# A change to a kernel

A Trainium2 kernel in Tile. Each change is traced through the code before it is run; then its result is given, and at the end why.

## The inputs

From the reference program:

~~~python
D_MODEL = 1024
BATCH = 1
SEQ = 1024
DEPTH = 4
CTX_LEN = 256
GRID_W = 64
N_MIXERS = 3
WIDTH = D_MODEL
POOL_WINDOWS = (2, 4, 8, 16)
N_POOL_GROUPS = 4
POOL_GROUP = WIDTH // N_POOL_GROUPS
HEAD_DIM = 64
N_HEADS = WIDTH // HEAD_DIM
WIN_ROWS_MAX = 8
WIN_COLS = 16
CONV_WIDTH = 3
EPS = 1e-6
N_POOL_LAYERS = (DEPTH + 2) // 3
N_NA_LAYERS = (DEPTH + 1) // 3
N_CONV_LAYERS = DEPTH // 3
kernel_name = "hybrid_pool_natten_shortconv_dit"
_drawn_inputs = setup_inputs
def setup_inputs(seed: int = 0) -> dict:
    key = jax.random.key(seed)
    ks = jax.random.split(key, 20)
    nrm = jax.random.normal
    d, w = D_MODEL, WIDTH
    return {
        "x": nrm(ks[0], (BATCH, SEQ, d), jnp.float32),
        "c": nrm(ks[1], (BATCH, d), jnp.float32),
        "ctx": nrm(ks[2], (BATCH, CTX_LEN, d), jnp.float32),
        "c_ctx": nrm(ks[3], (d,), jnp.float32),
        "norm_g": 1.0 + 0.02 * nrm(ks[4], (DEPTH, d), jnp.float32),
        "ada_w": 0.5 * d ** -0.5 * nrm(ks[5], (DEPTH, d, 3 * d), jnp.float32),
        "ada_b": 0.01 * nrm(ks[6], (DEPTH, 3 * d), jnp.float32),
        "pool_w_in": d ** -0.5 * nrm(ks[7], (N_POOL_LAYERS, d, 2 * w), jnp.float32),
        "pool_w_grp": POOL_GROUP ** -0.5 * nrm(ks[8], (N_POOL_LAYERS, N_POOL_GROUPS, POOL_GROUP, POOL_GROUP), jnp.float32),
        "pool_scale": 1.0 + 0.1 * nrm(ks[9], (N_POOL_LAYERS, w), jnp.float32),
        "pool_w_out": w ** -0.5 * nrm(ks[10], (N_POOL_LAYERS, w, d), jnp.float32),
        "na_w_in": d ** -0.5 * nrm(ks[11], (N_NA_LAYERS, d, 4 * w), jnp.float32),
        "na_rpb": 0.1 * nrm(ks[12], (N_NA_LAYERS, N_HEADS, 2 * WIN_ROWS_MAX - 1, 2 * WIN_COLS - 1), jnp.float32),
        "na_w_out": w ** -0.5 * nrm(ks[13], (N_NA_LAYERS, w, d), jnp.float32),
        "conv_w_in": d ** -0.5 * nrm(ks[14], (N_CONV_LAYERS, d, 4 * w), jnp.float32),
        "conv_dw": CONV_WIDTH ** -0.5 * nrm(ks[15], (N_CONV_LAYERS, CONV_WIDTH, w), jnp.float32),
        "conv_db": 0.01 * nrm(ks[16], (N_CONV_LAYERS, w), jnp.float32),
        "conv_w_out": w ** -0.5 * nrm(ks[17], (N_CONV_LAYERS, w, d), jnp.float32),
        "final_g": 1.0 + 0.02 * nrm(ks[18], (d,), jnp.float32),
    }
def setup_inputs(seed=0):
    import zlib
    import numpy as np
    out = dict(_drawn_inputs(seed))
    spreads = {}
    factors = {'ctx': 2.981,
     'norm_g': 4.291,
     'ada_b': 3.778,
     'na_rpb': 8.0,
     'conv_db': 64.0,
     'final_g': 8.147}
    for name, (base, spread) in spreads.items():
        noise = np.random.default_rng([zlib.crc32(name.encode()), seed]).standard_normal(out[name].shape)
        drawn = base * np.exp(spread * noise) if base else spread * noise
        out[name] = __import__('jax').numpy.asarray(drawn.astype(out[name].dtype))
    for name, factor in factors.items():
        out[name] = (out[name] * factor).astype(out[name].dtype)
    return out
~~~

## The kernel

This version passes the check below. Parts that the changes do not touch are left out, as marked.

~~~python
import itertools
import numpy as np
import concourse.bacc as bacc
import concourse.bass as bass
import concourse.tile as tile
from concourse import mybir
from concourse.bass_utils import run_bass_kernel_spmd
F32 = mybir.dt.float32
F32R = mybir.dt.float32r
BF16 = mybir.dt.bfloat16
I32 = mybir.dt.int32
AF = mybir.ActivationFunctionType
ALU = mybir.AluOpType
E = mybir.EngineType
P = 128
D = 1024
KT = D // P
SEQ = 1024
CTX = 256
HALF = 512
ROWS = 16
GW = 64
HEADS = 16
HD = 64
CB = 8
NB = GW // CB
DEPTH = 4
EPS = 1e-6
NEG = -1e30
MROWS = ROWS + 3 * CB
V_NG, V_AB, V_PS, V_CW, V_CB, V_FG = 0, 32, 128, 144, 168, 176
V_ALL = 184
class Net:
    def __init__(self, tc, ins, out):
        self.tc, self.nc, self.i, self.out = tc, tc.nc, ins, out
        self.n = 0
    def nm(self, s):
        self.n += 1
        return f"{s}_{self.n}"
    def slot(self, shape, dt=F32):
        return self.pa.tile(shape, dt, tag="a", name=self.nm("a"))
    def small(self, shape, dt=F32, tag="sm", bufs=4):
        return self.pc.tile(shape, dt, tag=tag, name=self.nm(tag), bufs=bufs)
    def bank(self, shape=(P, HALF)):
        return self.pp.tile(list(shape), F32, tag="mm", name=self.nm("mm"), bufs=self.banks)
    def split(self, hi, lo, src, lo_engine=None):
        self.nc.scalar.activation(hi, src, AF.Copy)
        (lo_engine or self.nc.vector).tensor_tensor(lo, src, hi.bitcast(F32), op=ALU.subtract)
    def weight(self, src, c0=0, c1=1024, own=False, raw=None, lo_engine=None):
        nc = self.nc
        if raw is None:
            raw = self.pw.tile([P, 1024], F32, tag="raw", name=self.nm("raw"), bufs=3)
# ... lines 53 to 55 left out
        else:
            hi = self.pw.tile([P, 1024], F32R, tag="whi", name=self.nm("whi"))
            lo = self.pw.tile([P, 1024], F32R, tag="wlo", name=self.nm("wlo"))
# ... lines 59 to 61 left out
    def mm3(self, ps, w, h, ks, begin=True, end=True):
        t = self.nc.tensor
        ks = list(ks)
        for k in ks:
            wh, wl = w(k)
            hh, hl = h(k)
            t.matmul(ps, wh, hh, start=(begin and k == ks[0]), stop=False)
            t.matmul(ps, wh, hl, start=False, stop=False)
            t.matmul(ps, wl, hh, start=False, stop=(end and k == ks[-1]))
    def wk(self, W):
        return lambda k: (W[0][:, k * P:(k + 1) * P], W[1][:, k * P:(k + 1) * P])
    def gemm(self, W, h, ch, ks=range(KT)):
        if ch not in h:
            self.flush()
        ps = self.bank()[:, :(CTX if ch == "c" else HALF)]
        self.mm3(ps, self.wk(W), lambda k: h[ch][k], ks)
        self.tick()
        return ps
    def later(self, delay, fn):
        self.hooks.append([delay, fn])
    def tick(self):
        if self.hooks:
            self.hooks[0][0] -= 1
            if self.hooks[0][0] <= 0:
                self.hooks.pop(0)[1]()
    def flush(self):
        while self.hooks:
            self.hooks.pop(0)[1]()
    def ada_tile(self, l, conds, j, raw=None):
        nc = self.nc
        if raw is None:
            raw = self.pw.tile([P, 1024], F32, tag="raw", name=self.nm("raw"), bufs=3)
            nc.sync.dma_start(raw[:], self.i["ada"][l, j])
        for c in conds:
            junk = self.small([P, 1024], BF16, tag="junk", bufs=1)
            b = V_AB + 24 * l + j
            nc.vector.tensor_tensor_reduce(
                out=junk[:], in0=raw[:], in1=self.sil[c][:], scale=1.0, scalar=self.vec[:, b:b + 1],
                op0=ALU.mult, op1=ALU.add, accum_out=self.AB[l, c][1][:, j:j + 1])
    def gain(self, l, c, k0=0, k1=KT):
        A, m = self.AB[l, c]
        g = V_NG + 8 * l
        self.nc.vector.scalar_tensor_tensor(A[:, k0:k1], m[:, KT + k0:KT + k1], 1.0, self.vec[:, g + k0:g + k1],
                                            op0=ALU.add, op1=ALU.mult)
    def ada_all(self, l, x_parts, c_parts=()):
        for part in (1, 0, 2):
            conds = [c for c, ps in (("x", x_parts), ("c", c_parts)) if part in ps]
            if not conds:
                continue
            for k in range(KT):
                self.ada_tile(l, conds, part * KT + k)
                yield
            if part == 1:
                for c in conds:
                    self.gain(l, c)
        yield
    def background(self, n=None):
        for _ in range(self.bg_rate if n is None else n):
            while self.bg:
                try:
                    next(self.bg[0])
                    break
                except StopIteration:
                    self.bg.pop(0)
    def finish_background(self):
        while self.bg:
            self.background(1)
    def gate(self, l, c="x"):
        return self.AB[l, c][1][:, 2 * KT:3 * KT]
    def sumsq_start(self, n):
        return self.slot([P, 2, HALF]), self.slot([P, 2, HALF]), n
    def sumsq_add(self, st, x, k, engine=None):
        acc, sq, n = st
        nc = self.nc
        if k == 0:
            nc.scalar.activation(acc[:, 0, :n], x, AF.Square)
        elif k == KT - 1:
            nc.scalar.activation(acc[:, 1, :n], x, AF.Square)
        else:
            nc.scalar.activation(sq[:, k % 2, :n], x, AF.Square)
            (engine or nc.gpsimd).tensor_tensor(acc[:, 0, :n], acc[:, 0, :n], sq[:, k % 2, :n], op=ALU.add)
    def rstd_tokens(self, st):
        return self.rstd_chain(self.rstd_sums(st))
    def rstd_sums(self, st):
        acc, _, n = st
        ps = self.bank()
        for j in range(n // P):
            for s in range(2):
                self.nc.tensor.matmul(ps[:, j:j + 1], acc[:, s, j * P:(j + 1) * P], self.ones[:, 0:1], start=s == 0, stop=s == 1)
        return ps, n
    def rstd_chain(self, sums):
        nc = self.nc
        ps, n = sums
# ... lines 155 to 161 left out
        for _ in range(3):
# ... lines 163 to 172 left out
    def rstd_spread(self, dg, n):
        bc = self.bank()
        for j in range(n // P):
            self.nc.tensor.matmul(bc[:, j * P:(j + 1) * P], self.ones[:], dg[:, j, :], start=True, stop=True)
        return bc[:, :n]
    def norm_later(self, xs, st, l, c, n, h, key, delays=(1, 1)):
        got = []
        self.later(delays[0], lambda: got.append(self.rstd_tokens(st)))
        def spread():
            got.append((self.rstd_spread(*got[0]), self.hparts(n)))
        def some(k0):
            rs, dst = got[1]
            for k in range(k0, k0 + 2):
                self.modulate_k(xs[k], rs, l, c, k, *dst[k], n, None, k % 2)
            if k0 + 2 == KT:
                h[key] = dst
# ... lines 189 to 191 left out
    def modulate_k(self, x, rs, l, c, k, hi, lo, n, pool=None, act=False):
        nc = self.nc
        A, m = self.AB[l, c]
        A, B = A[:, k:k + 1], m[:, k:k + 1]
        xh = self.pt.tile([P, HALF], F32, tag="t2", name=self.nm("xh"), bufs=3)[:, :n]
        nc.vector.tensor_tensor(xh, x, rs, op=ALU.mult)
        nc.scalar.activation(hi, xh, AF.Identity, bias=B, scale=A)
        if act:
            nc.scalar.activation(xh, xh, AF.Identity, bias=B, scale=A)
        else:
            nc.vector.tensor_scalar(xh, xh, A, B, op0=ALU.mult, op1=ALU.add)
        (nc.gpsimd if (k % 2 if pool is None else pool) else nc.vector).tensor_tensor(lo, xh, hi.bitcast(F32), op=ALU.subtract)
    def hparts(self, n=HALF):
        r = []
        if n == HALF:
            for k in range(KT):
                t = self.slot([P, 2, HALF], F32R)
                r.append((t[:, 0, :], t[:, 1, :]))
        else:
            for k in range(0, KT, 2):
                t = self.slot([P, 4, n], F32R)
                r += [(t[:, 0, :], t[:, 1, :]), (t[:, 2, :], t[:, 3, :])]
        return r
    def xtiles(self, n=HALF):
        r = []
        s = 1024 // n
        for k in range(0, KT, s):
            t = self.slot([P, s, n])
            r += [t[:, j, :] for j in range(s)]
            self.pair.setdefault(id(r), []).append(t)
        return r
    def stats(self, xs, n, engine=None):
        st = self.sumsq_start(n)
        for k in range(KT):
            self.sumsq_add(st, xs[k], k, engine)
        return st
    def out_proj(self, wsrc, y, l, chunks, xold, spill, order=range(KT), ks={}):
        nc = self.nc
        for ch in chunks:
            n = CTX if ch == "c" else HALF
            xn = self.xtiles(n)
            st = self.sumsq_start(n)
            g = self.gate(l, "c" if ch == "c" else "x")
            use = ks.get(ch, order)
            for k in range(KT):
                W = self.weight(wsrc[k], P * min(use), P * max(use) + P)
                old = xold(ch, k)
                ps = self.gemm(W, y, ch, use)
                nc.vector.scalar_tensor_tensor(xn[k], ps, g[:, k:k + 1], old, op0=ALU.mult, op1=ALU.add)
                if spill is not None and ch != "c":
                    nc.sync.dma_start(spill[k, :, ch * HALF:(ch + 1) * HALF], xn[k])
                self.sumsq_add(st, xn[k], k)
            yield ch, xn, st
    def old_from(self, src):
        def f(ch, k):
            t = self.pt.tile([P, HALF], F32, tag="t2", name=self.nm("xo"), bufs=3)
            if ch == "c":
                self.nc.sync.dma_start(t[:, :CTX], self.i["ctxT"][k])
                return t[:, :CTX]
            self.nc.sync.dma_start(t[:], src[k, :, ch * HALF:(ch + 1) * HALF])
            return t[:]
        return f
    POOL_ORDER = (6, 7, 4, 5, 2, 3, 0, 1)
    def pool_in(self, li, h, chunks, start=None):
        nc = self.nc
        win = self.i["pool_in"][li]
        y, yct, U, Uc, W = {}, {}, {}, {}, {}
        def put(t, ch, ps=None):
            kind, k = t
            if kind == "u" and k not in U:
                U[k] = self.pt.tile([P, 16 + SEQ + 16], F32, tag="U", name=self.nm("U"), bufs=3)
                nc.gpsimd.memset(U[k][:, 0:16], 0.0)
                nc.gpsimd.memset(U[k][:, 16 + SEQ:], 0.0)
            if kind == "g" and k not in y:
                sg = self.slot([P, 2, HALF])
                y[k] = {0: sg[:, 0, :], 1: sg[:, 1, :]}
                if "c" in chunks:
                    if k // 4 not in yct:
                        yct[k // 4] = self.slot([P, 4, CTX])
                    y[k]["c"] = yct[k // 4][:, k % 4, :]
            if kind == "u" and ch == "c":
                Uc[k] = self.pt.tile([P, 16 + CTX + 16], F32, tag="Uc", name=self.nm("Uc"), bufs=2)
                nc.gpsimd.memset(Uc[k][:, 0:16], 0.0)
                nc.gpsimd.memset(Uc[k][:, 16 + CTX:], 0.0)
            if ps is None:
                ps = self.gemm(W[t], h, ch)
            if kind == "g":
                nc.scalar.activation(y[k][ch], ps, AF.Silu)
            elif ch == "c":
                nc.scalar.activation(Uc[k][:, 16:16 + CTX], ps, AF.Copy)
            else:
                nc.scalar.activation(U[k][:, 16 + ch * HALF:16 + (ch + 1) * HALF], ps, AF.Copy)
        def weight(t, own=False):
            if t not in W:
                W[t] = self.weight(win[t[1] + (KT if t[0] == "g" else 0)], own=own)
        def mix(gi, ch, Wg):
            w = 2 << gi
            ks = (2 * gi, 2 * gi + 1)
            n = CTX if ch == "c" else HALF
            t0 = 0 if ch == "c" else ch * HALF
            if ch == "c":
                dt = self.slot([P, 4, CTX], F32R)
                dp = [(dt[:, 0, :], dt[:, 1, :]), (dt[:, 2, :], dt[:, 3, :])]
            else:
                dp = []
                for j in range(2):
                    dt = self.slot([P, 2, HALF], F32R)
                    dp.append((dt[:, 0, :], dt[:, 1, :]))
            for j, k in enumerate(ks):
                u = Uc[k] if ch == "c" else U[k]
                length = n + w
                prev, off = u, 16 + t0 - w // 2
                step = 1
                while step < w:
                    length -= step
                    s = self.pt.tile([P, HALF + 16], F32, tag="S", name=self.nm("S"), bufs=2)
                    nc.gpsimd.tensor_tensor(s[:, :length], prev[:, off:off + length],
                                            prev[:, off + step:off + step + length], op=ALU.add)
                    prev, off = s, 0
                    step *= 2
                e, m = 16 * gi, w // 2 - 1
                if ch in (0, "c"):
                    nc.vector.tensor_tensor(prev[:, 0:m + 1], prev[:, 0:m + 1], self.edge[:, e:e + m + 1], op=ALU.mult)
                if ch in (1, "c") and m:
                    nc.vector.tensor_tensor(prev[:, n - m:n], prev[:, n - m:n], self.edge[:, e + 8:e + 8 + m], op=ALU.mult)
                d = self.pt.tile([P, HALF], F32, tag="t2", name=self.nm("d"), bufs=3)[:, :n]
                nc.vector.scalar_tensor_tensor(d, prev[:, :n], 1.0 / w, u[:, 16 + t0:16 + t0 + n],
                                               op0=ALU.mult, op1=ALU.subtract)
                self.split(dp[j][0], dp[j][1], d)
            def products():
                for j, k in enumerate(ks):
                    ps = self.bank()[:, :n]
                    self.mm3(ps, lambda kk: tuple(x[:, (2 * j + kk) * P:(2 * j + kk + 1) * P] for x in Wg),
                             lambda kk: dp[kk], range(2))
                    nc.vector.scalar_tensor_tensor(y[k][ch], ps, self.vec[:, V_PS + 8 * li + k:V_PS + 8 * li + k + 1],
                                                   y[k][ch], op0=ALU.mult, op1=ALU.mult)
            return products
        tiles = lambda gi: [("u", 2 * gi), ("u", 2 * gi + 1), ("g", 2 * gi), ("g", 2 * gi + 1)]
        todo = [t for gi in (3, 2, 1, 0) for t in tiles(gi)]
        if start is not None:
            head = self.FIRST
            with self.tc.manual_schedule(engines={E.DVE, E.Activation, E.Pool, E.SP}):
                start(put, W)
        else:
            head = todo[:4]
            for t in head:
                weight(t, True)
        for ch in (chunks if start is None else chunks[2:]):
            for t in head[3:] + head[:3]:
                put(t, ch)
        mixes = []
        for t in todo:
            kind, k = t
            if t not in head:
                weight(t)
                self.bg_rate = 3
                for ch in chunks:
                    put(t, ch)
            if kind == "u" and k % 2 == 0 and t not in head:
                while mixes:
                    mixes.pop(0)()
            if kind == "u" and k % 2 == 1:
                Wg = self.weight(self.i["pool_grp"][li, k // 2], 0, 512)
                mixes += [mix(k // 2, ch, Wg) for ch in chunks]
        while mixes:
            mixes.pop(0)()
        return y
    def run(self):
        tc, nc = self.tc, self.nc
        self.bg, self.bg_rate, self.hooks, self.pair, self.heads, self.qs = [], 2, [], {}, {}, {}
        with tc.tile_pool(name="pc", bufs=1) as self.pc, \
                tc.tile_pool(name="pw", bufs=3) as self.pw, \
                tc.tile_pool(name="pa", bufs=34) as self.pa, \
                tc.tile_pool(name="dr", bufs=1, space=bass.MemoryType.DRAM) as self.dr:
            self.scratch()
            with tc.manual_schedule(engines={E.PE}):
                self.banks = 8
                with tc.tile_pool(name="pp", bufs=1, space=bass.MemoryType.PSUM) as self.pp:
                    with tc.tile_pool(name="pt", bufs=2) as self.pt:
# ... lines 371 to 376 left out
                with tc.tile_pool(name="pt2", bufs=1) as self.pt, \
                        tc.tile_pool(name="pp2", bufs=1, space=bass.MemoryType.PSUM) as self.pp:
# ... lines 379 to 383 left out
                with tc.tile_pool(name="pp3", bufs=1, space=bass.MemoryType.PSUM) as self.pp, \
                        tc.tile_pool(name="pt3", bufs=2) as self.pt:
                    self.rest(y)
    def consts(self):
# ... lines 388 to 393 left out
        self.ones = self.pc.tile([P, P], F32, name="ones")
        nc.vector.memset(self.ones[:], 1.0)
        self.vec = self.pc.tile([P, V_ALL], F32, name="vec")
        self.ident = self.pc.tile([P, P], F32, name="ident")
        self.edge = self.pc.tile([P, 64], F32, name="edge")
        nc.sync.dma_start(self.vec[:], i["vecs"])
        nc.sync.dma_start(self.ident[:], i["ident"])
        for l, c in ((0, "x"), (0, "c"), (1, "x"), (1, "c"), (2, "x"), (3, "x")):
            self.AB[l, c] = (self.pc.tile([P, KT], F32, name=f"A{l}{c}"), self.pc.tile([P, 3 * KT], F32, name=f"M{l}{c}"))
    def load_pair(self, xs, src, k, off):
        n = HALF
        self.nc.sync.dma_start(self.pair[id(xs)][k // 2][:], src[k:k + 2, :, off:off + n].rearrange("k p n -> p k n"))
    def sil_row(self, r, c):
        t = self.pc.tile([P, D], F32, name=f"sil_{c}") if c == "x" else self.slot([P, D])
        self.nc.sync.dma_start(t[:], self.i["cc"][r])
        self.nc.scalar.activation(t[:], t[:], AF.Silu)
        self.sil[c] = t
    def scratch(self):
        d = self.dr
        self.x1 = d.tile([KT, P, SEQ], F32, name="x1")
        self.x2 = d.tile([KT, P, SEQ], F32, name="x2")
        self.x3 = d.tile([KT, P, SEQ], F32, name="x3")
        self.dq = [d.tile([2, HD, SEQ], F32R, name=f"dq{h}") for h in range(HEADS)]
        self.dk = [d.tile([2, HD, SEQ], F32R, name=f"dk{h}") for h in range(HEADS)]
        self.dkc = [d.tile([2, HD, CTX], F32R, name=f"dkc{h}") for h in range(HEADS)]
        self.dv = [d.tile([NB + 2, P, P], F32R, name=f"dv{h}") for h in range(HEADS)]
        self.dg = [d.tile([P, SEQ], F32, name=f"dgate{h}") for h in range(HEADS // 2)]
        self.dy = [d.tile([P, SEQ], F32, name=f"dy{h}") for h in range(HEADS // 2)]
        self.dmask = d.tile([2, MROWS, SEQ], F32R, name="dmask")
    def load_x(self, src, n, off=0):
        xs = self.xtiles(n)
        for k in range(KT):
            self.nc.sync.dma_start(xs[k], src[k, :, off:off + n])
        return xs
    FIRST = (("u", 6), ("u", 7), ("g", 6), ("g", 7), ("g", 4), ("g", 5))
# ... lines 429 to 445 left out
        for ch, xn, st in self.out_proj(i["pool_out"][0], yp, 0, (0, 1, "c"), self.old_from(i["xP"]), self.x1, self.POOL_ORDER):
# ... lines 447 to 449 left out
    def start(self, h, put, W):
        nc, i = self.nc, self.i
        win = i["pool_in"][0]
        tiles = self.FIRST
# ... lines 454 to 456 left out
        def fetch(k, w=True):
            if w and k < len(tiles):
                t = tiles[k]
                wraw[t] = self.slot([P, 1024])
                nc.sync.dma_start(wraw[t][:], win[t[1] + (KT if t[0] == "g" else 0)])
            for part in (1, 0):
                raws[part, k] = self.slot([P, 1024])
                nc.sync.dma_start(raws[part, k][:], i["ada"][0, part * KT + k])
        def ada(c, k):
            for part in (1, 0):
                self.ada_tile(0, [c], part * KT + k, raws.pop((part, k), None))
            self.gain(0, c, k, k + 1)
        def spread(dg):
            t = self.slot([P, HALF])
            nc.scalar.activation(t[:, :dg[1]], self.rstd_spread(*dg), AF.Copy)
            return t[:, :dg[1]]
        def split_weight(k):
            W[tiles[k]] = self.weight(None, own=k < 3, raw=wraw[tiles[k]], lo_engine=nc.gpsimd)
        for k in range(3):
            fetch(k)
        st = self.stats(x0, HALF, nc.vector)
        split_weight(0)
        dg = self.rstd_tokens(st)
        ada("x", 0)
        rs = spread(dg)
        h[0] = self.hparts()
        done = {t: 0 for t in tiles}
        ps = {}
        def products(k):
            for t in tiles[:k + 1]:
                if t not in ps:
                    ps[t] = self.bank()
                self.mm3(ps[t], self.wk(W[t]), lambda q: h[0][q], range(done[t], k + 1), begin=done[t] == 0, end=k == KT - 1)
                done[t] = k + 1
        def step0(k):
            self.modulate_k(x0[k], rs, 0, "x", k, *h[0][k], HALF, True, True)
            if k + 1 < len(tiles):
                split_weight(k + 1)
            if k + 3 < KT:
                fetch(k + 3)
            if k + 1 < KT:
                ada("x", k + 1)
# ... lines 499 to 517 left out
        self.sil_row(1, "c")
        xc = self.load_x(i["ctxT"], CTX)
        stc = self.sumsq_start(CTX)
        nc.sync.dma_start(self.edge[:], i["edge"])
        h[1] = []
        def step1(k):
            t = self.slot([P, 2, HALF], F32R)
            h[1].append((t[:, 0, :], t[:, 1, :]))
            self.modulate_k(x1[k], rs1, 0, "x", k, *h[1][k], HALF, True, True)
            for q in (2 * k, 2 * k + 1):
                if q < KT:
                    self.sumsq_add(stc, xc[q], q)
        def fetch_c(k):
            raws[1, k] = self.slot([P, 1024]) if k < 6 else self.pw.tile([P, 1024], F32, tag="raw", name=self.nm("raw"), bufs=3)
            raws[0, k] = self.pw.tile([P, 1024], F32, tag="raw", name=self.nm("raw"), bufs=3)
            for part in (1, 0):
                nc.sync.dma_start(raws[part, k][:], i["ada"][0, part * KT + k])
        def stepc(k):
            self.modulate_k(xc[k], rsc, 0, "c", k, *h["c"][k], CTX, k < 6 and k % 2, k < 6 and k % 2)
        fetch_c(0)
        step1(0)
        step1(1)
        for t in tiles:
            put(t, 0, ps0[t])
        ps = {t: self.bank() for t in tiles}
        for k in range(KT):
            if k + 1 < KT:
# ... lines 545 to 550 left out
            if k == 5:
                h["c"] = self.hparts(CTX)
                rsc = spread(dg)
            if k >= 6:
                for q in (range(6) if k == 6 else (6, 7)):
                    stepc(q)
            for t in tiles:
                self.mm3(ps[t], self.wk(W[t]), lambda q: h[1][q], (k,), begin=k == 0, end=k == KT - 1)
            if k == 2:
                sums = self.rstd_sums(stc)
        for t in tiles:
            put(t, 1, ps[t])
        for r in range(2):
            a = self.slot([P, SEQ])
            b = self.slot([P, SEQ], F32R)
            nc.sync.dma_start(a[:MROWS, :], i["mask"][r])
            nc.scalar.activation(b[:MROWS, :], a[:MROWS, :], AF.Copy)
            nc.sync.dma_start(self.dmask[r].bitcast(F32), b[:MROWS, :].bitcast(F32))
    def store_kq(self, part, hp, ch, ps):
        nc = self.nc
        n = CTX if ch == "c" else HALF
        t = self.slot([P, 2, HALF], F32R)
        if part == "k":
            nc.scalar.activation(t[:, 0, :n], ps, AF.Copy)
            nc.vector.tensor_tensor(t[:, 1, :n], ps, t[:, 0, :n].bitcast(F32), op=ALU.subtract)
        else:
            nc.scalar.activation(t[:, 0, :n], ps, AF.Copy, scale=HD ** -0.5)
            nc.vector.scalar_tensor_tensor(t[:, 1, :n], ps, HD ** -0.5, t[:, 0, :n].bitcast(F32),
                                           op0=ALU.mult, op1=ALU.subtract)
        for a in range(2):
            if ch == "c":
                d = self.dkc[2 * hp + a][:]
            else:
                d = (self.dk if part == "k" else self.dq)[2 * hp + a][:, :, ch * HALF:(ch + 1) * HALF]
            nc.sync.dma_start(d.rearrange("s d t -> d s t").bitcast(F32), t[a * HD:(a + 1) * HD, :, :n].bitcast(F32))
    def kq_steps(self, pairs, h, early=None):
        src = {"k": KT, "q": 0, "g": 3 * KT}
        items = []
        gates = [hp for hp in range(KT) if hp not in self.GATES]
        for hp in pairs:
            items += [("k", hp, 0), ("k", hp, 1), ("k", hp, "c"), ("q", hp, 0), ("q", hp, 1)]
            if early is not None and hp < pairs[-1] and len(gates) > 2:
                g = gates.pop(0)
                items += [("g", g, 0), ("g", g, 1)]
        if early is not None:
            items += [("g", g, ch) for ch in (0, 1) for g in gates]
        W = {}
        for n, (part, hp, ch) in enumerate(items):
            for p, q, _ in items[n:n + 3]:
                if (p, q) not in W:
                    W[p, q] = self.weight(self.i["na_in"][src[p] + q])
            ps = self.bank()[:, :CTX if ch == "c" else HALF]
            for k in range(KT):
                self.mm3(ps, self.wk(W[part, hp]), lambda q: h[ch][q], (k,), begin=k == 0, end=k == KT - 1)
                if k == KT - 1:
                    if part == "g":
                        self.store_gate(hp, ch, ps)
                    else:
                        self.store_kq(part, hp, ch, ps)
                if early is not None and n >= len(items) - 2:
                    next(early, None)
                yield
    def na_first(self, h):
        nc, i = self.nc, self.i
        def v_block(Wv, q, c):
            if c < NB:
                if c // 4 not in h:
                    self.flush()
                hs = lambda k: tuple(t[:, (c % 4) * P:(c % 4 + 1) * P] for t in h[c // 4][k])
            else:
                if "c" not in h:
                    self.flush()
                hs = lambda k: tuple(t[:, (c - NB) * P:(c - NB + 1) * P] for t in h["c"][k])
            ps = self.bank()[:, :256]
            self.mm3(ps, hs, lambda k: tuple(Wv[k // 4][s][:, (k % 4) * 256:(k % 4 + 1) * 256] for s in range(2)), range(KT))
            t = self.slot([P, 4, 2, HD], F32R)
            pv = ps.rearrange("p (a d) -> p a d", a=4)
            nc.scalar.activation(t[:, :, 0, :], pv, AF.Copy)
            nc.vector.tensor_tensor(t[:, :, 1, :], pv, t[:, :, 0, :].bitcast(F32), op=ALU.subtract)
            for a in range(4):
                nc.sync.dma_start(self.dv[4 * q + a][c].bitcast(F32),
                                  t[:, a].rearrange("p s d -> p (s d)").bitcast(F32))
        Wv = {}
        for q, cs in ((0, (0, 1, 2, 3)), (1, (0, 1, 2, 3)), (0, (4, 5, 6, 7)), (1, (4, 5, 6, 7)), (0, (8, 9)), (1, (8, 9)),
                      (2, range(NB + 2)), (3, range(NB + 2))):
            if q not in Wv:
                Wv[q] = [self.weight(i["na_v"][q, s], own=q == 1) for s in range(2)]
            for n, c in enumerate(cs):
                v_block(Wv[q], q, c)
                if n % 2:
                    self.tick()
        for _ in self.kq_steps((0,), h):
            pass
        for hp in self.GATES:
            if hp == 2:
                self.load_keys(0)
                self.load_queries(0, 0)
            W = self.weight(i["na_in"][3 * KT + hp])
            t = self.slot([P, SEQ])
            for ch in (0, 1):
                nc.scalar.activation(t[:, ch * HALF:(ch + 1) * HALF], self.gemm(W, h, ch), AF.Silu)
            nc.sync.dma_start(self.dg[hp][:], t[:])
    GATES = range(4)
    RATE = 1.55
    EARLY = range(6)
    def store_gate(self, hp, ch, ps):
        nc = self.nc
        t = self.slot([P, HALF])
        nc.scalar.activation(t[:], ps, AF.Exp, scale=-1.0)
        nc.vector.tensor_scalar(t[:], t[:], 1.0, None, op0=ALU.add)
        nc.vector.reciprocal(t[:], t[:])
        nc.vector.tensor_tensor(t[:], ps, t[:], op=ALU.mult)
        nc.sync.dma_start(self.dg[hp][:, ch * HALF:(ch + 1) * HALF], t[:])
    def y_rows(self, y, p):
        t = self.slot([P, 2, HALF], F32R)
        src = y.rearrange("p (b r c) -> p r b c", b=NB, r=ROWS)[:, 8 * p:8 * p + 8]
        hi, lo = t[:, 0, :], t[:, 1, :]
        self.split(hi.rearrange("p (r b c) -> p r b c", r=8, b=NB), lo.rearrange("p (r b c) -> p r b c", r=8, b=NB), src)
        return hi, lo
    def y_load(self, k):
        t = self.slot([P, SEQ])
        self.nc.sync.dma_start(t[:], self.dy[k][:])
        return t
    def x1_rows(self, ch, k, engine=None):
        t = self.slot([P, SEQ])
        self.nc.sync.dma_start(t[:], self.x1[k])
        o = self.slot([P, HALF])
        dst = o.rearrange("p (r b c) -> p r b c", r=8, b=NB)
        src = t.rearrange("p (b r c) -> p r b c", b=NB, r=ROWS)[:, 8 * ch:8 * ch + 8]
        if engine is self.nc.scalar:
            engine.activation(dst, src, AF.Copy)
        else:
            self.nc.gpsimd.tensor_copy(dst, src)
        return o[:]
    def out_ahead(self):
# ... lines 686 to 689 left out
        self.W0 = self.wout(0)
        yield
        yield
        yield
        for k in self.EARLY:
            yield
            self.yp0.append(self.y_rows(self.ys[k], 0))
            yield
    def out_steps(self):
        nc = self.nc
        self.share = self.xtiles()
        W = {0: self.W0}
        for n in range(KT):
# ... lines 703 to 706 left out
            for k in self.EARLY:
                if n == 1:
                    self.yp1.append(self.y_rows(self.ys[k], 1))
                self.mm3(ps[:], self.wk(W[n]), lambda q: self.yp0[q], (k,), begin=k == self.EARLY[0], end=k == self.EARLY[-1])
                if k == self.EARLY[-1]:
                    nc.vector.scalar_tensor_tensor(self.share[n], ps[:], self.gate(1)[:, n:n + 1], old, op0=ALU.mult, op1=ALU.add)
                yield
    def load_keys(self, h):
        ld = lambda d, s: self.nc.sync.dma_start(d.bitcast(F32), s.bitcast(F32))
        KA, KB = (self.slot([P, SEQ], F32R) for _ in range(2))
        KC = self.slot([P, 1024], F32R)
        V = self.slot([P, NB, P], F32R)
        ld(KA[0:HD], self.dk[h][0])
        ld(KA[HD:P], self.dk[h][0])
        ld(KC[0:HD, 0:CTX], self.dkc[h][0])
        ld(KC[HD:P, 0:CTX], self.dkc[h][0])
        ld(KB[0:HD], self.dk[h][1])
        ld(KB[HD:HD + MROWS], self.dmask[1])
        ld(KC[0:HD, CTX:2 * CTX], self.dkc[h][1])
        ld(V[:], self.dv[h][0:NB].rearrange("c p d -> p c d"))
        ld(KC[:, 512:768].rearrange("p (c d) -> p c d", c=2), self.dv[h][NB:NB + 2].rearrange("c p d -> p c d"))
        self.heads[h] = (KA, KB, KC, V)
    def load_queries(self, h, f):
        ld = lambda d, s: self.nc.sync.dma_start(d.bitcast(F32), s.bitcast(F32))
        Q = self.slot([P, 2, HALF], F32R)
        s = slice(f * HALF, (f + 1) * HALF)
        ld(Q[:, 0, :], self.dq[h][:, :, s].rearrange("s d t -> (s d) t"))
        ld(Q[0:HD, 1, :], self.dq[h][0, :, s])
        ld(Q[HD:HD + MROWS, 1, :], self.dmask[0, :, s])
        self.qs[h, f] = Q
    def na_attend(self, hx):
        nc, i = self.nc, self.i
        hi = self.pt.tile([P, 6, 256], F32R, name="pthi")
        lo = self.pt.tile([P, 6, 256], F32R, name="ptlo")
        for t in (hi, lo):
            nc.gpsimd.memset(t[:, 0, P:2 * P].bitcast(F32), 0.0)
            nc.gpsimd.memset(t[:, 5, 0:P].bitcast(F32), 0.0)
        KK = HD + MROWS
        heads, qs, pairs, tiles = {}, {}, {}, {}
        ys = {}
        def load(h):
            if h not in self.heads:
                self.load_keys(h)
            bias = self.pt.tile([P, 384], F32, tag="bias", name=self.nm("bias"), bufs=2)
            nc.sync.dma_start(bias[:], i["bias"][h])
            heads[h] = self.heads.pop(h) + (bias,)
        def load_q(h, f):
            if (h, f) not in self.qs:
                self.load_queries(h, f)
            qs[h, f] = self.qs.pop((h, f))
        def span(b):
            kb0, kb1 = max(b - 1, 0), min(b + 1, NB - 1)
            return kb0, kb1, (kb1 - kb0 + 1) * P
        def logits(n):
            h, b = divmod(n, NB)
            if n == 0:
                load(0)
                load_q(0, 0)
            if b == 1:
                load_q(h, 1)
            if b == 4 and h + 1 < HEADS:
                load(h + 1)
            if b == 5 and h + 1 < HEADS:
                load_q(h + 1, 0)
            Q = qs[h, b // 4]
            KA, KB, KC, V, bias = heads[h]
            kb0, kb1, L = span(b)
            S = self.pp.tile([P, 384], F32, tag="S", name=self.nm("S"), bufs=2)
            SC = self.pp.tile([P, CTX], F32, tag="SC", name=self.nm("SC"), bufs=1)
            q0 = slice((b % 4) * P, (b % 4 + 1) * P)
            k0 = slice(kb0 * P, kb0 * P + L)
            nc.tensor.matmul(S[:, 0:L], Q[:, 0, q0], KA[:, k0], start=True, stop=False)
            nc.tensor.matmul(S[:, 0:L], Q[0:KK, 1, q0], KB[0:KK, k0], start=False, stop=True)
            nc.tensor.matmul(SC[:], Q[:, 0, q0], KC[:, 0:CTX], start=True, stop=False)
            nc.tensor.matmul(SC[:], Q[0:HD, 1, q0], KC[0:HD, CTX:2 * CTX], start=False, stop=True)
            tiles[n] = (S, SC)
        def maximum(n):
            h, b = divmod(n, NB)
            bias = heads[h][4]
            S, SC = tiles[n]
            kb0, kb1, L = span(b)
            off = (kb0 - b + 1) * P
            lg = self.pt.tile([P, 640], F32, tag="lg", name=self.nm("lg"), bufs=1)
            mx = self.small([P, 2], tag="mx", bufs=6)
            nc.vector.tensor_scalar(lg[:, L:L + CTX], SC[:], 1.0, None, op0=ALU.mult, op1=ALU.max,
                                    accum_out=mx[:, 1:2])
            nc.vector.tensor_tensor_reduce(
                out=lg[:, 0:L], in0=S[:, 0:L], in1=bias[:, off:off + L], scale=1.0, scalar=-3e38,
                op0=ALU.add, op1=ALU.max, accum_out=mx[:, 0:1])
            nm = self.small([P, 1], tag="nmx", bufs=6)
            nc.vector.tensor_scalar(nm[:], mx[:, 0:1], mx[:, 1:2], -1.0, op0=ALU.max, op1=ALU.mult)
            tiles[n] = (lg, nm)
        def exponent(n):
            lg, nm = tiles[n]
            L = span(n % NB)[2]
            pr = self.pt.tile([P, 640], F32, tag="pr", name=self.nm("pr"), bufs=3)
            sm = self.small([P, 1], tag="ssum", bufs=6)
            nc.scalar.activation(pr[:, :L + CTX], lg[:, :L + CTX], AF.Exp, bias=nm[:], scale=1.0, accum_out=sm[:])
            tiles[n] = (pr, sm)
        def normalise(n):
            h, b = divmod(n, NB)
            pr, sm = tiles[n]
            L = span(b)[2] + CTX
            rs = self.small([P, 1], tag="rsum", bufs=6)
            nc.vector.reciprocal(rs[:], sm[:])
            nc.gpsimd.tensor_scalar(pr[:, :L], pr[:, :L], rs[:], 1.0, op0=ALU.mult, op1=ALU.mult)
        def transpose(n):
            h, b = divmod(n, NB)
            mp, qi = divmod(b, 2)
            pr, _ = tiles[n]
            kb0, kb1, L = span(b)
            loc = [(kb, (kb - kb0) * P) for kb in range(kb0, kb1 + 1)]
            cx = [("c", L), ("c", L + P)]
            order = [x for x in loc if x[0] <= 2 * mp + 1] + cx + [x for x in loc if x[0] > 2 * mp + 1]
            s0 = order[0][0] - (2 * mp - 1)
            nch = len(order)
            T = self.pp.tile([P, 1024], F32, tag="T", name=self.nm("T"), bufs=1)
            for s, (_, o) in enumerate(order):
                nc.tensor.transpose(T[:, s * P:(s + 1) * P], pr[:, o:o + P], self.ident[:])
            tv = T[:, :nch * P].rearrange("p (s q) -> p s q", s=nch)
            hv = hi[:, s0:s0 + nch, qi * P:(qi + 1) * P]
            lv = lo[:, s0:s0 + nch, qi * P:(qi + 1) * P]
            nc.scalar.activation(hv, tv, AF.Copy)
            tiles[n] = (lv, tv, hv)
        def remainder(n):
            lv, tv, hv = tiles.pop(n)
            nc.vector.tensor_tensor(lv, tv, hv.bitcast(F32), op=ALU.subtract)
        def values(m):
            h, mp = divmod(m, 4)
            hp, a = divmod(h, 2)
            KC, V = heads[h][2:4]
            if a == 0 and mp == 0:
                pairs[hp] = self.slot([P, SEQ])
            O = pairs[hp]
            ops = self.pp.tile([P, 256], F32, tag="O", name=self.nm("O"), bufs=1)
            seq = [3, 4] + [s for s in (0, 1, 2, 5) if 0 <= (2 * mp - 1 + s if s < 5 else 2 * mp + 2) < NB]
            for n, s in enumerate(seq):
                if s in (3, 4):
                    v = KC[:, 512 + (s - 3) * P:512 + (s - 2) * P]
                else:
                    v = V[:, 2 * mp - 1 + s if s < 5 else 2 * mp + 2, :]
                nc.tensor.matmul(ops[:], v, hi[:, s, :], start=(n == 0), stop=False)
                nc.tensor.matmul(ops[:], v, lo[:, s, :], start=False, stop=(n == len(seq) - 1))
            tt = self.small([P, 256], tag="junk", bufs=1)
            own, oth = slice(a * HD, (a + 1) * HD), slice((1 - a) * HD, (2 - a) * HD)
            nc.scalar.activation(tt[own, :], ops[oth, :], AF.Copy)
            nc.vector.tensor_tensor(O[own, mp * 256:(mp + 1) * 256], ops[own, :], tt[own, :], op=ALU.add)
            if mp == 3 and a == 1:
                sg = self.slot([P, SEQ])
                nc.sync.dma_start(sg[:], self.dg[hp][:])
                nc.gpsimd.tensor_tensor(O[:], O[:], sg[:], op=ALU.mult)
                if hp < KT - 2:
                    nc.sync.dma_start(self.dy[hp][:], O[:])
                else:
                    ys[hp] = O
        N = HEADS * NB
        def at(f, n):
            if 0 <= n < N:
                f(n)
        dense = itertools.chain(self.kq_steps(range(1, KT), hx, self.out_ahead()), self.out_steps())
        due = 16.0
        rate = self.RATE
        self.bg_rate = 0
        def fill(x):
            nonlocal due
            due += x
            while due >= 1:
                due -= 1
                next(dense, None)
        for n in range(-3, N + 4):
            at(normalise, n + 1)
# ... lines 878 to 889 left out
    def rest(self, ys):
        nc, i = self.nc, self.i
        late = [k for k in range(KT) if k not in self.EARLY]
        yp = {0: dict(enumerate(self.yp0)), 1: dict(enumerate(self.yp1))}
        for p in (0, 1):
            for k in late:
                yp[p][k] = self.y_rows(ys[k], p)
        def old1(ch, k):
            return self.share[k] if ch == 0 else self.x1_rows(ch, k)
        h = {}
        for ch, xn, st in self.out_proj(i["na_out"], yp, 1, (0, 1), old1, self.x2, late + list(self.EARLY), {0: late}):
            self.norm_later(xn, st, 2, "x", HALF, h, ch)
        self.bg = [self.ada_all(3, (0, 1, 2))]
        y = self.conv_in(h)
        self.finish_background()
        h = {}
        for ch, xn, st in self.out_proj(i["conv_out"], y, 2, (0, 1), self.old_from(self.x2), self.x3):
            self.norm_later(xn, st, 3, "x", HALF, h, ch)
        y32 = self.pool_in(1, h, (0, 1))
        yp = {0: self.hparts(), 1: self.hparts()}
        for ch in (0, 1):
            for k in self.POOL_ORDER:
                self.split(yp[ch][k][0], yp[ch][k][1], y32[k][ch])
        def finish(xn, ch, rs):
            for k in range(KT):
                o = self.pt.tile([P, HALF], F32, tag="t2", name=self.nm("xh"), bufs=3)
                nc.vector.scalar_tensor_tensor(o[:], xn[k], self.vec[:, V_FG + k:V_FG + k + 1], rs, op0=ALU.mult, op1=ALU.mult)
                nc.sync.dma_start(self.out[k, :, ch * HALF:(ch + 1) * HALF], o[:])
        for ch, xn, st in self.out_proj(i["pool_out"][1], yp, 3, (0, 1), self.old_from(self.x3), None, self.POOL_ORDER):
            got = []
            self.later(1, lambda st=st, got=got: got.append(self.rstd_tokens(st)))
            self.later(1, lambda xn=xn, ch=ch, got=got: finish(xn, ch, self.rstd_spread(*got[0])))
        self.flush()
    def conv_in(self, h):
        nc, i = self.nc, self.i
        yp = {0: [], 1: []}
        for k in range(KT):
            z = self.pt.tile([P, SEQ + 2], F32, tag="U", name=self.nm("z"), bufs=3)
            nc.gpsimd.memset(z[:, 0:1], 0.0)
            nc.gpsimd.memset(z[:, SEQ + 1:SEQ + 2], 0.0)
            W = {q: self.weight(i["conv_in"][q * KT + k], own=k == 0) for q in ((1, 2, 3, 0) if k == 0 else (1, 2, 3))}
            cg, sg = self.slot([P, SEQ]), self.slot([P, SEQ])
            bg = {}
            def put(q, ch):
                s = slice(ch * HALF, (ch + 1) * HALF)
                ps = self.gemm(W[q], h, ch)
                if q == 0:
                    bg[ch] = ps
                elif q == 1:
                    nc.scalar.activation(cg[:, s], ps, AF.Copy)
                elif q == 2:
                    nc.vector.tensor_tensor(z[:, 1 + ch * HALF:1 + (ch + 1) * HALF], ps, cg[:, s], op=ALU.mult)
                else:
                    nc.scalar.activation(sg[:, s], ps, AF.Silu)
# ... lines 944 to 967 left out
def _edges():
    e = np.ones((P, 4, 16), np.float32)
    for gi in range(4):
        w = 2 << gi
        for t in range(w // 2):
            e[:, gi, t] = w / (t + w // 2)
        for j in range(w // 2 - 1):
            e[:, gi, 8 + j] = w / ((w // 2 - 1 - j) + w // 2)
    return e.reshape(P, 64)
# ... lines 977 to 984 left out
        lo = min(max(q - 4, 0), ROWS - 8)
# ... lines 986 to 998 left out
def _ntiles(w, cols=P):
    k, n = w.shape
    return np.ascontiguousarray(w.reshape(k // P, P, n // cols, cols).transpose(2, 1, 0, 3)).reshape(n // cols, P, -1)
def _feat(a):
    f = a.reshape(-1, P)
    return np.ascontiguousarray(f.T)
def _blocks(xT):
    k = xT.shape[0]
    return np.ascontiguousarray(xT.reshape(k, P, ROWS, NB, CB).transpose(0, 1, 3, 2, 4)).reshape(k, P, SEQ)
def _bias(rpb):
    pad = np.zeros((HEADS, 31, 31), np.float32)
    pad[:, 8:23] = rpb
    r, c = np.divmod(np.arange(P), CB)
    dr = r[None, :] - r[:, None] + 15
    o = []
    for dl in (-1, 0, 1):
        dc = CB * dl + c[None, :] - c[:, None] + 15
        o.append(pad[:, dr, dc])
    return np.ascontiguousarray(np.concatenate(o, axis=2))
def kernel(x, c, ctx, c_ctx, norm_g, ada_w, ada_b, pool_w_in, pool_w_grp, pool_scale, pool_w_out,
           na_w_in, na_rpb, na_w_out, conv_w_in, conv_dw, conv_db, conv_w_out, final_g):
    A = lambda t: np.asarray(t)
# ... lines 1021 to 1045 left out
    ins = {k: nc.dram_tensor(f"in_{k}", v.shape, mybir.dt.from_np(v.dtype), kind="ExternalInput").ap()
           for k, v in arrays.items()}
    out = nc.dram_tensor("out_x", (KT, P, SEQ), F32, kind="ExternalOutput").ap()
# ... lines 1049 to 1054 left out
~~~

## The check

Each version is built for the chip and then run in the instruction-level simulator with its race detector on. The run must end, and the outputs must be finite and agree with the reference within bounds. A version can fail by a data race, a semaphore race, a deadlock, NaN or inf, wrong values, a read of memory that it has not written, or a refusal by the build. The simulator fills memory that was never written with NaN and refuses most reads of bytes that still belong to an earlier tile. Tile gives a tile its slot at its first write; tiles of one tag take their slots in the order in which the code first writes them, while other ready work may be reordered; a deadlock over slots is found when the kernel is built.

## Change 1, to the kernel above

~~~diff
--- before.py
+++ after.py
@@ -304,7 +304,7 @@
                 step = 1
                 while step < w:
                     length -= step
-                    s = self.pt.tile([P, HALF + 16], F32, tag="S", name=self.nm("S"), bufs=2)
+                    s = self.pt.tile([P, HALF + 16], F32, tag="S", name=self.nm("S"), bufs=1)
                     nc.gpsimd.tensor_tensor(s[:, :length], prev[:, off:off + length],
                                             prev[:, off + step:off + step + length], op=ALU.add)
                     prev, off = s, 0
@@ -572,9 +572,11 @@
         t = self.slot([P, 2, HALF], F32R)
         if part == "k":
             nc.scalar.activation(t[:, 0, :n], ps, AF.Copy)
+            yield 1
             nc.vector.tensor_tensor(t[:, 1, :n], ps, t[:, 0, :n].bitcast(F32), op=ALU.subtract)
         else:
             nc.scalar.activation(t[:, 0, :n], ps, AF.Copy, scale=HD ** -0.5)
+            yield 1
             nc.vector.scalar_tensor_tensor(t[:, 1, :n], ps, HD ** -0.5, t[:, 0, :n].bitcast(F32),
                                            op0=ALU.mult, op1=ALU.subtract)
         for a in range(2):
@@ -583,6 +585,7 @@
             else:
                 d = (self.dk if part == "k" else self.dq)[2 * hp + a][:, :, ch * HALF:(ch + 1) * HALF]
             nc.sync.dma_start(d.rearrange("s d t -> d s t").bitcast(F32), t[a * HD:(a + 1) * HD, :, :n].bitcast(F32))
+        yield
     def kq_steps(self, pairs, h, early=None):
         src = {"k": KT, "q": 0, "g": 3 * KT}
         items = []
@@ -594,7 +597,7 @@
                 items += [("g", g, 0), ("g", g, 1)]
         if early is not None:
             items += [("g", g, ch) for ch in (0, 1) for g in gates]
-        W = {}
+        W, store = {}, []
         for n, (part, hp, ch) in enumerate(items):
             for p, q, _ in items[n:n + 3]:
                 if (p, q) not in W:
@@ -603,13 +606,15 @@
             for k in range(KT):
                 self.mm3(ps, self.wk(W[part, hp]), lambda q: h[ch][q], (k,), begin=k == 0, end=k == KT - 1)
                 if k == KT - 1:
-                    if part == "g":
-                        self.store_gate(hp, ch, ps)
-                    else:
-                        self.store_kq(part, hp, ch, ps)
+                    store.append(self.store_gate(hp, ch, ps) if part == "g" else self.store_kq(part, hp, ch, ps))
+                elif store and next(store[0], 0) is None:
+                    store.pop(0)
                 if early is not None and n >= len(items) - 2:
                     next(early, None)
                 yield
+        for st in store:
+            for _ in st:
+                pass
     def na_first(self, h):
         nc, i = self.nc, self.i
         def v_block(Wv, q, c):
@@ -650,17 +655,19 @@
             for ch in (0, 1):
                 nc.scalar.activation(t[:, ch * HALF:(ch + 1) * HALF], self.gemm(W, h, ch), AF.Silu)
             nc.sync.dma_start(self.dg[hp][:], t[:])
-    GATES = range(4)
-    RATE = 1.55
+    GATES = range(8)
+    RATE = 1.25
     EARLY = range(6)
     def store_gate(self, hp, ch, ps):
         nc = self.nc
         t = self.slot([P, HALF])
         nc.scalar.activation(t[:], ps, AF.Exp, scale=-1.0)
+        yield 1
         nc.vector.tensor_scalar(t[:], t[:], 1.0, None, op0=ALU.add)
         nc.vector.reciprocal(t[:], t[:])
         nc.vector.tensor_tensor(t[:], ps, t[:], op=ALU.mult)
         nc.sync.dma_start(self.dg[hp][:, ch * HALF:(ch + 1) * HALF], t[:])
+        yield
     def y_rows(self, y, p):
         t = self.slot([P, 2, HALF], F32R)
         src = y.rearrange("p (b r c) -> p r b c", b=NB, r=ROWS)[:, 8 * p:8 * p + 8]
@@ -771,7 +778,7 @@
             Q = qs[h, b // 4]
             KA, KB, KC, V, bias = heads[h]
             kb0, kb1, L = span(b)
-            S = self.pp.tile([P, 384], F32, tag="S", name=self.nm("S"), bufs=2)
+            S = self.pp.tile([P, 384], F32, tag="S", name=self.nm("S"), bufs=1)
             SC = self.pp.tile([P, CTX], F32, tag="SC", name=self.nm("SC"), bufs=1)
             q0 = slice((b % 4) * P, (b % 4 + 1) * P)
             k0 = slice(kb0 * P, kb0 * P + L)
@@ -787,21 +794,19 @@
             kb0, kb1, L = span(b)
             off = (kb0 - b + 1) * P
             lg = self.pt.tile([P, 640], F32, tag="lg", name=self.nm("lg"), bufs=1)
-            mx = self.small([P, 2], tag="mx", bufs=6)
-            nc.vector.tensor_scalar(lg[:, L:L + CTX], SC[:], 1.0, None, op0=ALU.mult, op1=ALU.max,
-                                    accum_out=mx[:, 1:2])
+            mc = self.small([P, 1], tag="mx", bufs=6)
+            nc.vector.tensor_scalar(lg[:, L:L + CTX], SC[:], -1.0, None, op0=ALU.mult, op1=ALU.min, accum_out=mc[:])
+            nm = self.small([P, 1], tag="nmx", bufs=6)
             nc.vector.tensor_tensor_reduce(
-                out=lg[:, 0:L], in0=S[:, 0:L], in1=bias[:, off:off + L], scale=1.0, scalar=-3e38,
-                op0=ALU.add, op1=ALU.max, accum_out=mx[:, 0:1])
-            nm = self.small([P, 1], tag="nmx", bufs=6)
-            nc.vector.tensor_scalar(nm[:], mx[:, 0:1], mx[:, 1:2], -1.0, op0=ALU.max, op1=ALU.mult)
+                out=lg[:, 0:L], in0=S[:, 0:L], in1=bias[:, off:off + L], scale=-1.0, scalar=mc[:],
+                op0=ALU.add, op1=ALU.min, accum_out=nm[:])
             tiles[n] = (lg, nm)
         def exponent(n):
             lg, nm = tiles[n]
             L = span(n % NB)[2]
             pr = self.pt.tile([P, 640], F32, tag="pr", name=self.nm("pr"), bufs=3)
             sm = self.small([P, 1], tag="ssum", bufs=6)
-            nc.scalar.activation(pr[:, :L + CTX], lg[:, :L + CTX], AF.Exp, bias=nm[:], scale=1.0, accum_out=sm[:])
+            nc.scalar.activation(pr[:, :L + CTX], lg[:, :L + CTX], AF.Exp, bias=nm[:], scale=-1.0, accum_out=sm[:])
             tiles[n] = (pr, sm)
         def normalise(n):
             h, b = divmod(n, NB)
~~~

### Trace

**Step 1. The diff, hunk by hunk.**
- `mix`: SBUF tag "S" in `self.pt`, [P, 528] F32, goes from `bufs=2` to `bufs=1`.
- `store_kq` becomes a generator: `yield 1` after the ScalarE copy, a bare `yield` after the DMAs.
- `kq_steps`: a `store` list holds the generators, advanced on k = 0..6 of later items and drained at the end. It affects "mm" bank lifetimes and tag "a".
- `GATES = range(8)`, `RATE = 1.25`.
- `store_gate` becomes a generator too.
- `logits`: PSUM tag "S" goes from `bufs=2` to `bufs=1`.
- `maximum`: `mc` [P, 1] under tag "mx"; signs flipped, `min` in place of `max`, `scalar=mc[:]`, and the result goes straight to `nm`.
- `exponent`: `scale=-1.0`.

**Step 2. The prefix-sum tiles in `mix`.** The loop is

`s = self.pt.tile([P, HALF + 16], F32, tag="S", ..., bufs=1)`
`nc.gpsimd.tensor_tensor(s[:, :length], prev[:, off:off + length], prev[:, off + step:off + step + length], op=ALU.add)`
`prev, off = s, 0`

`todo` begins with gi = 3, so the first groups mixed have w = 16. Take ch = 0, n = 512, u = U[6]:
- Trip step=1: length = 528 - 1 = 527, off = 16 + 0 - 8 = 8. Tile s1 is written from U[6]. It takes the only slot.
- Trip step=2: length = 525. Tile s2 is first written by an add whose two inputs are s1[0:525] and s1[2:527].
- Trips step=4 and step=8: length 521 and 513, with s3 reading s2 and s4 reading s3.

Question: can s2 get a slot? A tile gets its slot at its first write, which is the step=2 add. With one slot, s1 must be released first. A release depends on all accessors of the tile, and the last accessor of s1 is this same step=2 add. The add waits for a slot, the slot waits for the release of s1, and the release waits for the add. That is a cycle of one instruction.

Could s2 simply reuse the bytes in place? The code asks for a new tile by a new `tile()` call, and `s` is not `prev`. Two live tiles of one tag need two slots. With `bufs=2` the count was exact: s3 took s1's slot after the step=2 add, and s4 took s2's.

Does any schedule avoid it? The cycle contains no other instruction, so reordering ready work cannot break it. Only gi = 0 (w = 2, a single trip) would pass. Groups 3, 2 and 1 all need at least two trips.

**Step 3. Is `mix` reached?** `pool_in` appends `mix(k // 2, ch, Wg)` for every odd "u" tile, with `mix` called immediately and only `products` deferred. The printed `rest` calls `self.pool_in(1, h, (0, 1))`, so even without relying on the left-out layer-0 lines the loop is traced with gi = 3. The finding holds on printed lines.

**Step 4. `store_kq` and `kq_steps`.** Item n appends its generator at k = 7. In item n+1, k = 0 runs the ScalarE copy and gets 1, so it is not popped. At k = 1 the subtract and DMAs run, `None` comes back and `pop(0)` follows. At k = 2..6 the list is empty. The bank of item n is thus read after the k = 0 and k = 1 products of item n+1, which needs two "mm" banks. The value of `self.banks` in that phase is left out and nothing is concluded from it.

Is dk[0] stored before `load_keys(0)`? `kq_steps((0,), h)` is exhausted by the `for`, so its closing drain has run, and the loads at hp == 2 come afterwards. For the later pairs the final item's drain comes after its last `yield`; `itertools.chain` reaches it before `out_steps`. Whether each pair's keys precede their load depends partly on the left-out main loop.

**Step 5. `GATES = range(8)`.** `gates` becomes empty, so no "g" item is made and the range(8) loop writes every `self.dg[hp]`, hp 0..7, before attention reads it. The `for g in gates` comprehension yields nothing. `store_gate` is left unused.

**Step 6. PSUM tag "S" with one buffer.** Does it add a cycle? S and SC are both written in `logits(n)` and both last read in `maximum(n)`. SC already has `bufs=1`, so PE already waited for the SC read of `maximum(n-1)`. The S read is the next VectorE operation there, needing `mc`, `bias`, the `lg` tile the SC read already obtained, and a slot for `nm`, whose tag "nmx" has `bufs=6`. No later matmul feeds it. This one closes; it costs overlap only.

**Step 7. Softmax signs.** `mc` is min(-SC), an accumulator output read as a pointer scalar by the next VectorE instruction. The Trainium skill's VectorE page warns that such a read is stale without a semaphore, but this is a tracked tile dependency and Tile emits the wait. If `scale` applies to the sum, lg = -(S + bias), nm = -max, and exp(-lg + nm) is the wanted value. If it applied to `in0` alone, the bias sign would be wrong. The printed calls with scale 1.0 do not decide between these, so it is a possible second fault (F). The instruction takes one S operand in PSUM and one bias in SBUF, which respects the limit of one PSUM tensor input, and `scalar` as a [P, 1] tile is already used in `ada_tile`.

**Step 8. Weighing.** The `mix` cycle is certain on every schedule and is found at build, before any value is computed. The scale order and the unseen bank count are only possibilities and would be met later. The forecast is that the build reports a deadlock over the single "S" slot in the pool's window sums, at the step=2 add of a group with w of 4 or more.

Verdict before the run: it deadlocks (chance of passing: 2 in 100).

### Result

The version deadlocked.

~~~text
DeadlockException: Deadlock detected!
Tile Uc_258_1349 (needed by I-1350, InstMemset from kernel.py::274) is waiting for a slot of tag 'Uc' of pool 'pt' (bufs=2); all of that tag's slots are held by Uc_209_1113, Uc_211_1142.
Tile U_278_1450 (needed by I-1451, InstMemset from kernel.py::263) is waiting for a slot of tag 'U' of pool 'pt' (bufs=3); all of that tag's slots are held by U_122_662, U_123_666, U_255_1294.
Tile S_220_1207 (needed by I-1208, InstTensorTensor from kernel.py::308) is waiting for a slot of tag 'S' of pool 'pt' (bufs=1); all of that tag's slots are held by S_219_1205.
Tile whi_325_1633 (needed by I-1635, InstActivation from kernel.py::47) is waiting for a slot of tag 'whi' of pool 'pw' (bufs=3); all of that tag's slots are held by whi_215_1199, whi_267_1428, whi_284_1536.
Tile raw_364_1895 (needed by I-1896, InstDMACopy from kernel.py::94) is waiting for a slot of tag 'raw' of pool 'pw' (bufs=3); all of that tag's slots are held by raw_324_1631, raw_344_1781, raw_361_1889.
If the tiles on a line above must be live at the same time, raise bufs= for their tag or give some of them another tag.
  line 1054, in kernel: with tile.TileContext(nc) as tc:
~~~

## Trying a fix

Step 2 found this fault: `S_220_1207` wants the one "S" slot of `pt` for I-1208, and `S_219_1205`, which that add reads, holds it. The waits for "Uc", "U", "whi" and "raw" are likely queued behind it. The ladder needs two slots.

~~~diff
--- before.py
+++ after.py
@@ -305,5 +305,5 @@
                 while step < w:
                     length -= step
-                    s = self.pt.tile([P, HALF + 16], F32, tag="S", name=self.nm("S"), bufs=1)
+                    s = self.pt.tile([P, HALF + 16], F32, tag="S", name=self.nm("S"), bufs=2)
                     nc.gpsimd.tensor_tensor(s[:, :length], prev[:, off:off + length],
                                             prev[:, off + step:off + step + length], op=ALU.add)
~~~

Two slots let each add write one tile while reading the other, as in the passing kernel, and bring back only that kernel's space. What the deadlock hid remains untested: whether `scale=-1.0` multiplies the sum of `S` and `bias`, whether rate 1.25 traces every store before its load, and the bank count. Keys of pair hp need about 40*hp steps; the pace depends on the left-out loop but looks matched. Chance of passing: 80 in 100.

The patched version passed the check.

The run confirms that the second slot clears the deadlock and that the rest of the change passes with it; the patched version was not run on a chip. It cures the fault and gives up only the change's `bufs=1` in `mix`. The forecast's remark that the pace "looks matched" guessed at the left-out loop; the pass shows no failure there, not which margin is left. The try's 40*hp steps count whole pairs from pair 1 on. The keys are the first three of a pair's five items, so the last key store of pair hp is traced in step 40*hp - 14.

## Why change 1 failed

A tile gets its slot at its first write and gives it up only after its last access, so an instruction that writes a new tile while reading the previous tile of the same tag needs two slots. The setup gives the slot at the first write, step 2 the release, and the reads through `prev` in `mix` give the rest.

Before the change, `bufs=2` protected these lines: one slot for the input, one for the output, and the third tile could follow the first.

On a chip. The build stops while the instructions are being ordered, so no program exists and nothing reaches a chip.

On a chip. The build stops while the instructions are being ordered, so no program exists and nothing reaches a chip.

The trace in hindsight. Step 2 decided it, and its lengths recount as 527, 525, 521 and 513; groups 3, 2 and 1 take four, three and two trips. Step 4 went too far in saying, on the printed lines alone, that the deferred reads need two "mm" banks: they use only the products of item n, and the printed lines close no cycle there.

The patched version keeps the `scale=-1.0` reduction of step 7, PSUM tag "S" with one buffer (step 6), `GATES = range(8)` and the deferred stores. Its pass means that neither the sign doubt of step 7 nor the bank count that step 4 left open was a second fault under the check. Step 6, which held that one buffer for PSUM tag "S" closes no cycle, agrees with that run.

To carry over. When a change lowers `bufs` on a tag, check whether the first write of a new tile reads an earlier tile of that tag, or whether a later use of that earlier tile must wait for that write. Each such earlier tile still holds its slot, and the new tile needs one more; with fewer slots the build deadlocks.
